# A change to a kernel

A Trainium2 kernel in Tile. Each change is traced through the code before it is run; then its result is given, and at the end why.

## The inputs

From the reference program:

~~~python
D_MODEL = 1024
BATCH = 1
SEQ = 256
DEPTH = 1
HEAD_DIM = 64
HEADS_DIFF = 4
HEADS_MOBA = 8
N_HEADS_TOTAL = HEADS_DIFF + HEADS_MOBA
DIFF_WIDTH = HEADS_DIFF * 2 * HEAD_DIM
MOBA_WIDTH = HEADS_MOBA * HEAD_DIM
MIX_WIDTH = DIFF_WIDTH + MOBA_WIDTH
IN_PROJ_WIDTH = 3 * MIX_WIDTH
DIFF_Q_BLOCK = 128
MOBA_BLOCK = 256
MOBA_TOPK = 3
MOBA_Q_CHUNK = 16
NUM_BUCKETS = 32
MAX_DISTANCE = 2048
N_GROUPS = 4
EXPERTS_PER_GROUP = 8
N_EXPERTS = N_GROUPS * EXPERTS_PER_GROUP
EXPERTS_PER_TOKEN = 2
EXPERT_HIDDEN = 256
DISPATCH_CHUNK = 256
RMS_EPS = 1e-6
NEG_INF = -1e30
kernel_name = 'hybrid_diffattn_moba_hier_moe'
_drawn_inputs = setup_inputs
def setup_inputs(seed: int = 0) -> dict:
    key = jax.random.key(seed)
    ks = jax.random.split(key, 20)
    f32 = jnp.float32
    def nrm(k, shape, scale):
        return jax.random.normal(k, shape, f32) * scale
    def gain(k, shape):
        return 1.0 + 0.05 * jax.random.normal(k, shape, f32)
    return {
        'x': nrm(ks[0], (BATCH, SEQ, D_MODEL), 1.0),
        'norm1_g': gain(ks[1], (DEPTH, D_MODEL)),
        'w_in': nrm(ks[2], (DEPTH, D_MODEL, IN_PROJ_WIDTH), D_MODEL ** -0.5),
        'diff_q_g': gain(ks[3], (DEPTH, HEAD_DIM)),
        'diff_k_g': gain(ks[4], (DEPTH, HEAD_DIM)),
        'lambda_q1': nrm(ks[5], (DEPTH, HEAD_DIM), 0.1),
        'lambda_k1': nrm(ks[6], (DEPTH, HEAD_DIM), 0.1),
        'lambda_q2': nrm(ks[7], (DEPTH, HEAD_DIM), 0.1),
        'lambda_k2': nrm(ks[8], (DEPTH, HEAD_DIM), 0.1),
        'diff_sub_g': gain(ks[9], (DEPTH, 2 * HEAD_DIM)),
        'moba_q_g': gain(ks[10], (DEPTH, HEAD_DIM)),
        'moba_k_g': gain(ks[11], (DEPTH, HEAD_DIM)),
        'rel_bias': nrm(ks[12], (NUM_BUCKETS, N_HEADS_TOTAL), 0.5),
        'w_out': nrm(ks[13], (DEPTH, MIX_WIDTH, D_MODEL), MIX_WIDTH ** -0.5),
        'norm2_g': gain(ks[14], (DEPTH, D_MODEL)),
        'router_group': nrm(ks[15], (DEPTH, D_MODEL, N_GROUPS), D_MODEL ** -0.5),
        'router_expert': nrm(ks[16], (DEPTH, N_GROUPS, D_MODEL, EXPERTS_PER_GROUP), D_MODEL ** -0.5),
        'w_gate': nrm(ks[17], (DEPTH, N_EXPERTS, D_MODEL, EXPERT_HIDDEN), D_MODEL ** -0.5),
        'w_up': nrm(ks[18], (DEPTH, N_EXPERTS, D_MODEL, EXPERT_HIDDEN), D_MODEL ** -0.5),
        'w_down': nrm(ks[19], (DEPTH, N_EXPERTS, EXPERT_HIDDEN, D_MODEL), EXPERT_HIDDEN ** -0.5),
    }
def setup_inputs(seed=0):
    import zlib
    import numpy as np
    out = dict(_drawn_inputs(seed))
    spreads = {}
    factors = {'lambda_q1': 8.0, 'moba_q_g': 3.675, 'moba_k_g': 3.434}
    for name, (base, spread) in spreads.items():
        noise = np.random.default_rng([zlib.crc32(name.encode()), seed]).standard_normal(out[name].shape)
        drawn = base * np.exp(spread * noise) if base else spread * noise
        out[name] = __import__('jax').numpy.asarray(drawn.astype(out[name].dtype))
    for name, factor in factors.items():
        out[name] = (out[name] * factor).astype(out[name].dtype)
    return out
~~~

## The kernel

This version passes the check below. Parts that the changes do not touch are left out, as marked.

~~~python
from contextlib import ExitStack
import numpy as np
import concourse.bass as bass
import concourse.tile as tile
from concourse import mybir
from concourse._compat import with_exitstack
F32 = mybir.dt.float32
F32R = mybir.dt.float32r
BF16 = mybir.dt.bfloat16
I32 = mybir.dt.int32
U32 = mybir.dt.uint32
AF = mybir.ActivationFunctionType
ALU = mybir.AluOpType
AX = mybir.AxisListType
PSUM = bass.MemoryType.PSUM
DRAM = bass.MemoryType.DRAM
P = 128
S = 256
D = 1024
NC = S // P
KC = D // P
HD = 64
E = 32
HID = 256
CAP = 32
EPS = 1e-6
LAMBDA_INIT = 0.8 - 0.6 * float(np.exp(-0.3 * 0))
RING = 16
SPLIT = 4
LATE, LATE2 = 4, 2
SLOTS = RING + LATE + LATE2
CUTS = (0,256,512,768,896,1024)
OVER_E = 28
ROWS_Q = 4
A_COLS = {}
_n = 0
for _name, _w in (("ident", P), ("g1", KC), ("gq", 2), ("gk", 2), ("sub", 1), ("g2", KC), ("g2p", KC),
                  ("iota", E), ("iota1", CAP), ("tri", P), ("router", KC * 40), ("lam", 4 * HD)):
    A_COLS[_name] = (_n, _n + _w)
    _n += _w
A_KEPT, A_LAM = A_COLS["tri"][0], A_COLS["lam"][0]
NB = 384
@with_exitstack
def hybrid_layer_kernel(ctx: ExitStack, tc: tile.TileContext, x, xt, w_in, w_out, w_gate, w_up, w_down, smalls, relb, out):
    nc = tc.nc
    ring = ctx.enter_context(tc.tile_pool(name="ring", bufs=RING))
    per = ctx.enter_context(tc.tile_pool(name="per", bufs=1))
    dram = ctx.enter_context(tc.tile_pool(name="dram", bufs=1, space=DRAM))
    sm = per.tile([P, A_KEPT], F32, name="sm")
    x2 = per.tile([P, NC, D], F32, name="x2")
    rstd = per.tile([P, NC], F32, name="rstd")
    neglam = per.tile([P, 1], F32, name="neglam")
    def col(name, i=None):
        a, b = A_COLS[name]
        return sm[:, a:b] if i is None else sm[:, a + i : a + i + 1]
    ident = col("ident")
# ... lines 57 to 59 left out
    zeros = per.tile([P, P], BF16, name="zeros")
    nc.vector.memset(zeros, 0.0)
    def rows4(w, r0, c0):
        return w[r0 : r0 + 512, c0 : c0 + 512].rearrange("(k p) f -> p k f", p=P)
# ... lines 64 to 67 left out
    for grp in range(2):
        for nh in range(2):
            units.append((rows4(w_out, grp * 512, nh * 512), 4, 1))
    place = {e: [0, 0, 0] for e in range(E)}
    def expert_unit(e, i):
        src = (w_gate, w_up, w_down)[i][e]
        place[e][i] = len(units)
        if i < 2:
            units.append((src.rearrange("(p k) f -> p k f", p=P), KC, 1))
        else:
            units.append((src.rearrange("(k p) f -> p k f", p=P), 2, 1))
    for e in range(E):
        expert_unit(e, 0)
# ... lines 81 to 86 left out
    units[0] = (*units[0][:2], 2)
    tiles = []
    early = {"units": 2}
    used = {"ring": [], "late": [], "late2": []}
    size = {"ring": RING, "late": LATE, "late2": LATE2}
    pools = {"ring": ring}
    LATE_AT = (30, 31, 32, 33)
    def home(j):
        if j >= 16 + SLOTS:
            return home(j - SLOTS)
        if j in LATE_AT:
            return "late"
        return "late2" if j >= 16 + RING + LATE else "ring"
    def fill(i, limit=len(units)):
        while len(tiles) < limit:
            j = len(tiles)
            h = home(j)
            if h not in pools:
                return
            cap = size[h] - (3 if h == "ring" and over_at - RING <= i < over_at else 0)
            if len(used[h]) >= cap and used[h][len(used[h]) - cap] >= i:
                return
            src, k, parts = units[j]
            t = pools[h].tile([P, 2048], F32, name=f"u{j}", tag=h)
            tv = t.rearrange("p (k f) -> p k f", k=k)
            for q in range(parts):
                if j == 0:
                    ks = slice(q * k // parts, (q + 1) * k // parts)
                    nc.sync.dma_start(tv[:, ks], src[:, ks])
                    xt_load(2, 4) if q == 0 else xt_load(4, 8)
                elif j < len(units) - 1:
                    nc.sync.dma_start(tv, src)
                else:
                    for a, b in zip(CUTS, CUTS[1:]):
                        nc.sync.dma_start(tv[:, :, a:b], src[:, :, a:b])
            tiles.append(t)
            used[h].append(j)
    def unit(i, low=None):
        fill(i if low is None else low, max(i + 1, early["units"]))
        return tiles[i]
    def rms_scale(ss, n, width, out_ap, pool):
        v = pool.tile([P, width], F32, name="rv", tag="rv", bufs=2)
        nc.vector.tensor_scalar(v, ss, 1.0 / n, EPS, op0=ALU.mult, op1=ALU.add)
        y0 = pool.tile([P, width], F32, name="ry", tag="ry", bufs=2)
        nc.scalar.activation(y0, v, AF.Ln)
        nc.scalar.activation(y0, y0, AF.Exp, scale=-0.5)
        t = pool.tile([P, width], F32, name="rt", tag="rt", bufs=2)
        nc.vector.tensor_tensor(t, y0, y0, op=ALU.mult)
        nc.vector.tensor_tensor(t, t, v, op=ALU.mult)
        nc.vector.tensor_scalar(t, t, -0.5, 1.5, op0=ALU.mult, op1=ALU.add)
        nc.vector.tensor_tensor(out_ap, y0, t, op=ALU.mult)
    def keep_warm(n, tag):
        if n:
            t = ps.tile([P, 512], F32, name="warm", tag=tag)
        for _ in range(n):
            nc.tensor.matmul(t, zeros, zeros.unsqueeze(1).broadcast_to([P, 4, P]), start=True, stop=True)
    mix = ExitStack()
    work = ExitStack()
    pm = work.enter_context(tc.tile_pool(name="pm", bufs=1, side="right"))
    ps = ctx.enter_context(tc.tile_pool(name="ps", bufs=2, space=PSUM))
    with ExitStack() as att:
        pq = att.enter_context(tc.tile_pool(name="pq", bufs=1))
        tiny = att.enter_context(tc.tile_pool(name="tiny", bufs=4))
        pa = att.enter_context(tc.tile_pool(name="pa", bufs=1))
        pw = att.enter_context(tc.tile_pool(name="pw", bufs=2))
        pd = att.enter_context(tc.tile_pool(name="pd", bufs=1))
        pb = att.enter_context(tc.tile_pool(name="pb", bufs=2))
        xhs = [p.tile([P, KC // 2, S], F32R, name="xh") for p in (pd, pm)]
        xls = [p.tile([P, KC // 2, S], F32R, name="xl") for p in (pd, pm)]
        qT = pq.tile([P, 4, S], F32, name="qT")
        kT = pq.tile([P, 4, S], F32, name="kT")
        rb = pb.tile([33, 12 + NB], F32, name="rb", tag="bias", bufs=3)
        rsb = pb.tile([12, NB], F32, name="rsb", tag="bias", bufs=3)
        rdr = dram.tile([12, NB], F32, name="rdr")
        gks = tiny.tile([P, 2], F32, name="gks", tag="gks", bufs=1)
        gsub = tiny.tile([P, 1], F32, name="gsub", tag="gsub", bufs=1)
        state = {}
        xts = [t.rearrange("p k t -> p (k t)") for t in (qT, kT)]
        def xt_load(a, b):
            half, j = divmod(a, KC // 2)
            nc.sync.dma_start(xts[half][:, j * S : (j + b - a) * S], xt[:, a * S : b * S])
        def x_split(k):
            half, j = divmod(k, KC // 2)
            src = xts[half][:, j * S : (j + 1) * S]
            h = xhs[half][:, j, :]
            nc.scalar.activation(h, src, AF.Copy, scale=col("g1", k))
            nc.vector.scalar_tensor_tensor(xls[half][:, j, :], src, col("g1", k), h.bitcast(F32),
                                           op0=ALU.mult, op1=ALU.subtract)
        def x_norm():
            for c in range(NC):
                sq = pa.tile([P, D], F32, name="sq", tag="vt")
                ss = tiny.tile([P, 1], F32, name="ss", tag="ss")
                nc.scalar.activation(sq, x2[:, c, :], AF.Square, accum_out=ss)
                rms_scale(ss, D, 1, rstd[:, c : c + 1], tiny)
        def scalars():
            lsc = tiny.tile([P, HD], F32, name="lsc", tag="lsc", bufs=1)
            ls = tiny.tile([P, 2], F32, name="ls", tag="ls", bufs=1)
            for i in range(2):
                a = i * 2 * HD
                nc.vector.tensor_tensor(lsc, lam[:, a : a + HD], lam[:, a + HD : a + 2 * HD], op=ALU.mult)
                nc.vector.tensor_reduce(ls[:, i : i + 1], lsc, axis=AX.X, op=ALU.add)
            nc.scalar.activation(ls, ls, AF.Exp)
            nc.vector.scalar_tensor_tensor(neglam, ls[:, 1:2], -LAMBDA_INIT, ls[:, 0:1], op0=ALU.add, op1=ALU.subtract)
            nc.vector.scalar_tensor_tensor(gks, col("gq"), HD**-0.5, col("gk"), op0=ALU.mult, op1=ALU.mult)
            nc.vector.tensor_scalar(gsub, col("sub"), 1.0 - LAMBDA_INIT, None, op0=ALU.mult)
        def bias_table():
            pb = ps.tile([P, 512], F32, name="pb", tag="tr")
            nc.tensor.matmul(pb[:12, :NB], rb[:, :12], rb[:, 12:], start=True, stop=True)
            nc.vector.tensor_copy(rsb, pb[:12, :NB])
            nc.sync.dma_start(rdr, rsb)
        def bias_loads():
            state["bias"] = [bias_tile(h0, nc.sync) for h0 in (0, 2, 4)]
        def bias_tile(h0, eng):
            t = pb.tile([P, 2, 256], F32, name="bias", tag="bias", bufs=3)
            src = bass.AP(tensor=rdr.tensor, offset=rdr.offset + h0 * NB, ap=[[1, P], [NB, 2], [1, 256]])
            eng.dma_start(t, src)
            return t
        def stage(u, k):
            raw = unit(u)[:, k * 512 : (k + 1) * 512]
            hi = pm.tile([P, 512], F32R, name="hi", tag="hi", bufs=SPLIT)
            lo = pm.tile([P, 512], F32R, name="lo", tag="lo", bufs=SPLIT)
            nc.scalar.activation(hi, raw, AF.Copy)
            (nc.gpsimd if u * 4 + k in (0,3,) else nc.vector).tensor_tensor(lo, raw, hi.bitcast(F32), op=ALU.subtract)
            return hi, lo
        def product_calls(hls, c, k0, first, last, pp, cols=slice(0, 512)):
            pp = pp[:, : cols.stop - cols.start]
            for kk, (hi, lo) in enumerate(hls):
                half, k = divmod(k0 + kk, KC // 2)
                ah = xhs[half][:, k, c * P : (c + 1) * P]
                al = xls[half][:, k, c * P : (c + 1) * P]
                for i, (a, w) in enumerate(((ah, hi), (al, hi), (ah, lo))):
                    yield lambda a=a, w=w, kk=kk, i=i: nc.tensor.matmul(
                        pp, a, w[:, cols], start=first and kk == 0 and i == 0, stop=last and kk == len(hls) - 1 and i == 2)
        def products(*args):
            for call in product_calls(*args):
                state["mm"] = call()
        def new_pp():
            return [ps.tile([P, 512], F32, name="pp", tag="pp") for _ in range(NC)]
        def post_qk(pps, g):
            ss = tiny.tile([P, NC, 8], F32, name="ssq", tag="ssq")
            raws = []
            for c in range(NC):
                raw = pb.tile([P, 8, HD], F32, name="qk", tag="qk", bufs=2)
# ... lines 230 to 234 left out
            for c in range(NC):
                sq = ps.tile([P, 512], F32, name="sq", tag="lg")
                nc.scalar.activation(sq, raws[c].rearrange("p h d -> p (h d)"), AF.Square)
                nc.vector.tensor_reduce(ss[:, c, :], sq.rearrange("p (h d) -> p h d", h=8), axis=AX.X, op=ALU.add)
            r = tiny.tile([P, NC, 8], F32, name="rq", tag="rq")
# ... lines 240 to 243 left out
        def heads_transposed(raws, dst, gscale):
            for c in range(NC):
                pt = ps.tile([P, 512], F32, name="pt", tag="tr")
                flat = raws[c].rearrange("p h d -> p (h d)")
                for j in range(4):
                    nc.tensor.transpose(pt[:, j * P : (j + 1) * P], flat[:, j * P : (j + 1) * P], ident)
                nc.scalar.activation(
                    dst[:, :, c * P : (c + 1) * P], pt.rearrange("p (j t) -> p j t", j=4), AF.Copy,
                    scale=1.0 if gscale is None else gscale)
        def post_v(pps):
            state["vt"] = dst = pa.tile([P, NC, 512], F32, name="vt", tag="vt")
            for c in range(NC):
                nc.scalar.activation(dst[:, c, :], pps[c], AF.Copy, scale=rstd[:, c : c + 1])
        def backward(ap):
            (ps_, pn), (_, n_) = ap.ap
            return bass.AP(tensor=ap.tensor, offset=ap.offset + n_ - 1, ap=[[ps_, pn], [-1, n_]])
        def step_a(g, hp):
            bt = state["bias"][hp // 2 if g == 0 else 2 + hp]
            lgs = [ps.tile([P, 512], F32, name="lg", tag="lg") for _ in range(2)]
            n = pw.tile([P, 2, 384], F32, name="n", tag="n", bufs=2)
# ... lines 264 to 270 left out
            for c in range(NC):
                nk = (c + 1) * P
                cs = slice(c * P, c * P + nk)
                mn = tiny.tile([P, 2], F32, name="mn", tag="mn")
                s = tiny.tile([P, 2], F32, name="s", tag="s")
# ... lines 276 to 281 left out
                rr = tiny.tile([P, 2], F32, name="rr", tag="rr")
# ... lines 283 to 286 left out
                else:
                    nc.vector.tensor_copy(state["rinv"][:, c, hp : hp + 1], rr[:, 0:1])
                    f = tiny.tile([P, 1], F32, name="f", tag="f")
                    nc.vector.scalar_tensor_tensor(f, s[:, 0:1], neglam, rr[:, 1:2], op0=ALU.mult, op1=ALU.mult)
                    nc.vector.scalar_tensor_tensor(n[:, 0, cs], n[:, 1, cs], f, n[:, 0, cs], op0=ALU.mult, op1=ALU.add)
        def step_b(g, hp):
            for m in range(1 if g == 0 else 2):
                pt = ps.tile([P, 512], F32, name="pt", tag="tr")
                for i in range(3):
                    nc.tensor.transpose(pt[:, i * P : (i + 1) * P], state[("n", g, hp)][:, m, i * P : (i + 1) * P], ident)
                w = pw.tile([P, 384], F32, name="wT", tag="wT", bufs=4)
                if m == 0:
                    nc.scalar.activation(w, pt[:, :384], AF.Copy)
                else:
                    nc.vector.tensor_copy(w, pt[:, :384])
                state[("wT", g, hp, m)] = w
        def step_c(g, hp):
# ... lines 304 to 310 left out
            at = ps.tile([P, 512], F32, name="at", tag="av")
# ... lines 312 to 321 left out
        def begin():
            state["av"] = [ps.tile([P, 512], F32, name="av", tag="av") for _ in range(NC)]
            state["rinv"] = tiny.tile([P, NC, 4], F32, name="rinv", tag="rinv")
        def finish():
            r = state["rinv"]
            r2 = tiny.tile([P, NC, 4], F32, name="r2", tag="r2")
            ss = tiny.tile([P, NC, 4], F32, name="ssa", tag="ssa")
            yt = pa.tile([P, NC, 512], F32, name="y", tag="vt")
# ... lines 330 to 336 left out
                nc.vector.tensor_reduce(ss[:, c, :], state["av"][c].rearrange("p (h d) -> p h d", h=4), axis=AX.X, op=ALU.add)
# ... lines 338 to 341 left out
        def transposed():
            for c in range(NC):
                flat = state["y"][c].rearrange("p h d -> p (h d)")
                pt = ps.tile([P, 512], F32, name="pt", tag="tr")
                for j in range(4):
                    nc.tensor.transpose(pt[:, j * P : (j + 1) * P], flat[:, j * P : (j + 1) * P], ident)
                pv = pt.rearrange("p (j t) -> p j t", j=4)
                h = xhs[0][:, :, c * P : (c + 1) * P]
                l = xls[0][:, :, c * P : (c + 1) * P]
                nc.scalar.activation(h, pv, AF.Copy, scale=gsub)
                nc.vector.scalar_tensor_tensor(l, pv, gsub, h.bitcast(F32), op0=ALU.mult, op1=ALU.subtract)
# ... lines 353 to 361 left out
        lam = pw.tile([P, 2, 384], F32, name="n", tag="n", bufs=2).rearrange("p m t -> p (m t)")[:, : 4 * HD]
        nc.sync.dma_start(lam, smalls[:, A_LAM : A_LAM + 4 * HD])
        def all_units():
            early["units"] = len(units)
        def attention(g, hp):
            return lambda: step_a(g, hp), lambda: step_b(g, hp), lambda: step_c(g, hp)
        (a0, b0, c0), (a1, b1, c1), (a2, b2, c2), (a3, b3, c3) = [attention(0, hp) for hp in range(4)]
        (d0, e0, f0), (d1, e1, f1), (d2, e2, f2), (d3, e3, f3) = [attention(1, hp) for hp in range(4)]
        def more_bias():
            state["bias"].append(bias_tile(2 * len(state["bias"]), nc.gpsimd))
# ... lines 372 to 379 left out
        def staged(i):
            for j in range(2 * i + SPLIT - 2, 2 * i + SPLIT):
                if j < 64:
                    ahead.append(stage(j // 4, j % 4))
            return [ahead.pop(0) for _ in range(2)]
# ... lines 385 to 410 left out
        for nh in range(2):
# ... lines 412 to 421 left out
    pools["late"] = ctx.enter_context(tc.tile_pool(name="late", bufs=LATE, reuse_waits="tile"))
    xq = ctx.enter_context(tc.tile_pool(name="xq", bufs=1, reuse_waits="tile"))
    x2q = xq.tile([P, NC, KC, P], F32, name="x2q")
    rt = ctx.enter_context(tc.tile_pool(name="rt", bufs=1, reuse_waits="tile"))
    ss2 = rt.tile([P, NC, 3], F32, name="ss2")
    xr = mix.enter_context(tc.tile_pool(name="xr", bufs=1, reuse_waits="tile"))
    tr = xr.tile([P, A_LAM - A_KEPT], F32, name="tr")
    nc.gpsimd.dma_start(tr, smalls[:, A_KEPT:A_LAM])
    tri = xr.tile([P, P], BF16, name="tri")
# ... lines 431 to 434 left out
    pls = [ps.tile([P, 512], F32, name="pl", tag="lg") for _ in range(NC)]
    sel = [{} for _ in range(NC)]
    def small(name, w, dt=F32, pool=None, tag=None, bufs=2):
        return (pool or rt).tile([P, w], dt, name=name, tag=tag or name, bufs=bufs)
    def added(c, n0, n, pp):
        for h in range(0, n, 256):
            dst = x2[:, c, n0 + h : n0 + h + 256]
            nc.vector.tensor_tensor(dst, dst, pp[:, h : h + 256], op=ALU.add)
            a = (n0 + h) // KC
            nc.gpsimd.tensor_copy(x2q[:, c, :, a : a + 256 // KC], dst.rearrange("t (p k) -> t k p", k=KC))
    def turned(c, n0, n, m):
        calls, xTs = [], []
        for h in range(n // m):
            pt = ps.tile([P, 512], F32, name="pt", tag="tr")[:, :m]
            src = x2[:, c, n0 + h * m : n0 + (h + 1) * m]
            dst = xr.tile([P, 2, P], F32, name="xT", tag="xT", bufs=3)
            def call(j, src=src, pt=pt, dst=dst, h=h):
                r = nc.tensor.transpose(pt[:, j * P : (j + 1) * P], src[:, j * P : (j + 1) * P], ident)
                if j == m // P - 1:
                    flat = dst.rearrange("p j t -> p (j t)")[:, :m]
                    if h == 1:
                        nc.vector.tensor_copy(flat, pt)
                    else:
                        nc.scalar.activation(flat, pt, AF.Copy)
                return r
# ... lines 460 to 463 left out
    def routed(c, n0, xTs):
        for j, (xT, i) in enumerate(xTs):
            k = n0 // P + j
            yield lambda k=k, xT=xT, i=i: nc.tensor.matmul(
                pls[c][:, :40], xT[:, i, :], rw[:, k, :], start=k == 0, stop=k == KC - 1)
    def squared(c, n0, n, pp, part):
        nc.scalar.activation(pp[:, :n], x2[:, c, n0 : n0 + n], AF.Square, accum_out=ss2[:, c, part : part + 1])
    def in_order(*calls):
        for call in calls:
            with tc.issue_after(state["mm"].ins):
                state["mm"] = call()
    def select(c):
        pl, d = pls[c], sel[c]
        gm, gi, pen = small("gm", 8), small("gi", 8, U32, xr), small("pen", 4, F32, xr)
        Lm, em, ei = small("Lm", E, F32, None, "t32", 3), small("em", 8), small("ei", 8, U32, xr)
        oh, mb = small("oh", 2 * E, BF16).rearrange("p (i e) -> p i e", i=2), small("mb", E, F32, None, "t32", 3)
        nc.vector.max(gm, pl[:, 32:40])
        nc.vector.max_index(gi, gm, pl[:, 32:40])
        nc.vector.tensor_tensor(pen, gi[:, 0:1].broadcast_to([P, 4]), col("iota")[:, 0:4], op=ALU.not_equal)
        nc.vector.scalar_tensor_tensor(
            Lm.rearrange("p (g e) -> p g e", g=4), pen.unsqueeze(2).broadcast_to([P, 4, 8]), -1.0e30,
            pl[:, 0:32].rearrange("p (g e) -> p g e", g=4), op0=ALU.mult, op1=ALU.add)
        nc.vector.max(em, Lm)
        nc.vector.max_index(ei, em, Lm)
        nc.vector.tensor_tensor(oh, ei[:, 0:2].unsqueeze(2).broadcast_to([P, 2, E]),
                                col("iota").unsqueeze(1).broadcast_to([P, 2, E]), op=ALU.is_equal)
        d["oh"] = oh
        prk = pl[:, 64 : 64 + E]
        in_order(*[lambda c2=c2, i=i: nc.tensor.matmul(
            prk, tri if c2 == c else ones, sel[c2]["oh"][:, i, :], start=c2 == 0 and i == 0, stop=c2 == c and i == 1)
            for c2 in range(c + 1) for i in range(2)])
        nc.vector.tensor_tensor(mb, oh[:, 0, :], oh[:, 1, :], op=ALU.add)
        nc.vector.scalar_tensor_tensor(R1[:, c, :], prk, 1.0, mb, op0=ALU.add, op1=ALU.mult)
        d.update(gm=gm, em=em)
    def token_scale(c):
        sst = small("sst", 1)
        nc.vector.tensor_tensor(sst, ss2[:, c, 0:1], ss2[:, c, 1:2], op=ALU.add)
        if c == 1:
            nc.vector.tensor_tensor(sst, sst, ss2[:, c, 2:3], op=ALU.add)
        rms_scale(sst, D, 1, rstd[:, c : c + 1], rt)
    def weights(c):
        r2, d = rstd[:, c : c + 1], sel[c]
        gm, em, oh = d["gm"], d["em"], d["oh"]
        ngm, gs, ge, ee, w1, w2 = (small(n, w, F32, ew) for n, w in (
            ("ngm", 2), ("gs", 1), ("ge", 4), ("ee", 1), ("w1", 1), ("w2", 1)))
        wa = small("wa", E, F32, None, "t32", 3)
        nc.vector.scalar_tensor_tensor(ngm[:, 0:1], gm[:, 0:1], -1.0, r2, op0=ALU.mult, op1=ALU.mult)
        nc.vector.scalar_tensor_tensor(ngm[:, 1:2], em[:, 0:1], -1.0, r2, op0=ALU.mult, op1=ALU.mult)
        nc.scalar.activation(ge, pls[c][:, 32:36], AF.Exp, bias=ngm[:, 0:1], scale=r2, accum_out=gs)
        nc.scalar.activation(ee, em[:, 1:2], AF.Exp, bias=ngm[:, 1:2], scale=r2)
        nc.vector.tensor_scalar(w1, ee, 1.0, gs, op0=ALU.add, op1=ALU.mult)
        nc.vector.reciprocal(w1, w1)
        nc.vector.tensor_tensor(w2, w1, ee, op=ALU.mult)
        nc.vector.tensor_scalar(wa, oh[:, 1, :], w2, None, op0=ALU.mult)
        nc.vector.scalar_tensor_tensor(W[:, c, :], oh[:, 0, :], w1, wa, op0=ALU.mult, op1=ALU.add)
    u = 16
    G = 4
    x2p = x2.rearrange("t c (p k) -> t c k p", k=KC)
    g2p = A_COLS["g2p"][0]
    def places(g, c):
        p = ew.tile([P, G, CAP], F32, name="Pm", tag="Pm", bufs=2)
        r = R1[:, c, g * G : (g + 1) * G].unsqueeze(2).broadcast_to([P, G, CAP])
        it = col("iota1").unsqueeze(1).broadcast_to([P, G, CAP])
        nc.vector.tensor_tensor(p, r, it, op=ALU.is_equal)
        ps_ = ew.tile([P, G * CAP], F32, name="Ps", tag="Ps", bufs=2)
        state["ps"] = nc.vector.tensor_scalar(ps_, p.rearrange("p g s -> p (g s)"), rstd[:, c : c + 1], None, op0=ALU.mult)
        return p, ps_
    def gathered(st, q4, pg, a, b):
        state["xe"] = nc.vector.tensor_tensor(
            st["xe"][:, q4 * 4 : q4 * 4 + 4, a:b], pg.rearrange("p (j t) -> p j t", j=4)[:, :, a:b],
            sm[:, g2p + q4 * 4 : g2p + q4 * 4 + 4].unsqueeze(2).broadcast_to([P, 4, b - a]), op=ALU.mult)
    def prep(g):
        st = {"g": g}
        st["P"] = [places(g, c) for c in range(NC)]
        st["xe"] = ew.tile([P, KC, G * CAP], F32, name="xe", tag="xe", bufs=1)
        for q4 in range(2):
            pg = ps.tile([P, 512], F32, name="pg", tag="tr")
            for j in range(4):
                for c in range(NC):
                    pe(nc.tensor.matmul(pg[:, j * P : (j + 1) * P], x2q[:, c, q4 * 4 + j, :], st["P"][c][1],
                                        start=c == 0, stop=c == NC - 1))
            gathered(st, q4, pg, 0, P)
        return st
    def weighted(st):
        g = st["g"]
        pt = ps.tile([P, 512], F32, name="ptr", tag="tr")
        for c in range(NC):
            q = st["P"][c][1].rearrange("p (g s) -> p g s", g=G)
            nc.vector.tensor_tensor(q, st["P"][c][0],
                                    W[:, c, g * G : (g + 1) * G].unsqueeze(2).broadcast_to([P, G, CAP]), op=ALU.mult)
            pe(nc.tensor.transpose(pt[:, c * P : (c + 1) * P], q.rearrange("p g s -> p (g s)"), ident))
        if g < E // G - 1:
            st["pT"] = ex.tile([P, S], F32, name="pT", tag="pT")
            st["o"] = ex.tile([P, D], F32, name="oG", tag="oG")
        else:
            t = pools["late"].tile([P, 2048], F32, name="oL", tag="late")
            st["o"], st["pT"] = t[:, :D], t[:, D : D + S]
        nc.scalar.activation(st["pT"], pt[:, :S], AF.Copy)
    def pe(call):
        state["mm"] = tc.keep_in_program_order(call)
    def half(e, st, i, low):
        j0 = (e % G) * CAP
        t = unit(place[e][i], low)
        wv = t.rearrange("p (k f) -> p k f", k=KC)
        pg = ps.tile([P, 512], F32, name="pgu", tag="pp")
        for r in range(KC // ROWS_Q):
            for q in range(ROWS_Q):
                k = q * (KC // ROWS_Q) + r
                pe(nc.tensor.matmul(pg[q * CAP : (q + 1) * CAP, :HID], st["xe"][:, k, j0 : j0 + CAP], wv[:, k, :],
                                    start=r == 0, stop=r == KC // ROWS_Q - 1, tile_position=(0, q * CAP)))
        return t, pg
    def gate(e, st):
        t, pg = half(e, st, 0, place[e - 1][0] if e else None)
        st["parts"] = t
        nc.scalar.activation(t[:, :HID], pg[:, :HID], AF.Copy)
        return t
    def up(e, st, t):
        _, pg = half(e, st, 1, place[e][0])
        nc.vector.tensor_copy(t[:, HID : 2 * HID], pg[:, :HID])
    def folded(t):
        pt = ps.tile([P, 512], F32, name="ptr", tag="tr")
        for j in range(4):
            pe(nc.tensor.transpose(pt[:, j * P : (j + 1) * P], t[:, j * P : (j + 1) * P], ident))
        parts = pt.rearrange("p (j q s) -> p j s q", j=4, q=ROWS_Q)
        gu = ew.tile([P, 4, CAP], F32, name="gu", tag="gu", bufs=1)
        nc.vector.tensor_reduce(gu[:, :2], parts[:, :2], axis=AX.X, op=ALU.add)
        nc.scalar.activation(gu[:, :2], gu[:, :2], AF.Silu)
        nc.vector.tensor_reduce(gu[:, 2:], parts[:, 2:], axis=AX.X, op=ALU.add)
        hT = ew.tile([P, 2, CAP], F32, name="hT", tag="hT", bufs=2)
        nc.vector.tensor_tensor(hT, gu[:, :2], gu[:, 2:], op=ALU.mult)
        return hT
    def warmed(n, tag):
        t = ps.tile([P, 512], F32, name="warm", tag=tag)
        for _ in range(n):
            pe(nc.tensor.matmul(t, zeros, zeros.unsqueeze(1).broadcast_to([P, 4, P]), start=True, stop=True))
    def down(e, st, hT, low):
        j0 = (e % G) * CAP
        dv = unit(place[e][2], low).rearrange("p (c n) -> p c n", c=2)
        pd = ps.tile([P, 512], F32, name="pd", tag="tr")
        for c in range(2):
            for j in range(4):
                pe(nc.tensor.matmul(pd[j * 32 : (j + 1) * 32, :256], hT[:, c, :], dv[:, c, j * 256 : (j + 1) * 256],
                                    start=c == 0, stop=c == 1, tile_position=(0, j * 32)))
        for j in range(4):
            dst = st["o"][j0 : j0 + CAP, j * 256 : (j + 1) * 256]
            if j % 2 == 0:
                nc.scalar.activation(dst, pd[j * 32 : (j + 1) * 32, :256], AF.Copy)
            else:
                nc.vector.tensor_copy(dst, pd[j * 32 : (j + 1) * 32, :256])
    y = []
    def combined(st, c, nh):
        pe(nc.tensor.matmul(y[c][nh], st["pT"][:, c * P : (c + 1) * P], st["o"][:, nh * 512 : (nh + 1) * 512],
                            start=st["g"] == 0, stop=st["g"] == E // G - 2))
        if st["g"] == E // G - 2:
            dst = x2[:, c, nh * 512 : (nh + 1) * 512]
            nc.vector.tensor_tensor(dst, dst, y[c][nh], op=ALU.add)
    def combine(st):
        if not y:
            y.extend([ps.tile([P, 512], F32, name="y", tag=t) for t in ("lg", "av")] for _ in range(NC))
        for c in range(NC):
            for nh in range(2):
                combined(st, c, nh)
    def last(e, st, hT):
        j0 = (e % G) * CAP
        dv = unit(place[e][2]).rearrange("p (c n) -> p c n", c=2)
        def first(j):
            pd = ps.tile([P, 512], F32, name="pd", tag="pp")
            a, b = CUTS[j], CUTS[j + 1]
            for c in range(2):
                pe(nc.tensor.matmul(pd[j0 : j0 + CAP, : b - a], hT[:, c, :], dv[:, c, a:b],
                                    start=c == 0, stop=c == 1, tile_position=(0, j0)))
            nc.scalar.activation(st["o"][j0 : j0 + CAP, a:b], pd[j0 : j0 + CAP, : b - a], AF.Copy)
        first(0)
        for j in range(len(CUTS) - 1):
            if j < len(CUTS) - 2:
                first(j + 1)
            cs = slice(CUTS[j], CUTS[j + 1])
            w = CUTS[j + 1] - CUTS[j]
            for c in range(NC):
                py = ps.tile([P, 512], F32, name="py", tag="lg" if c == 0 else "av")
                pe(nc.tensor.matmul(py[:, :w], st["pT"][:, c * P : (c + 1) * P], st["o"][:, cs], start=True, stop=True))
                nc.vector.tensor_tensor(x2[:, c, cs], x2[:, c, cs], py[:, :w], op=ALU.add)
            nc.sync.dma_start(out[:, cs].rearrange("(c p) n -> p c n", p=P), x2[:, :, cs])
    def overflow():
        rv = nc.values_load(flag[0:1, 0:1], min_val=0, max_val=S)
        used["ring"] += [over_at - 1] * 3
        with tc.If(rv > CAP):
            tA = ring.tile([P, 2048], F32, name="tA", tag="ring")
            tW = ring.tile([P, 2048], F32, name="tW", tag="ring")
            tH = ring.tile([P, 2048], F32, name="tH", tag="ring")
            xT = tA.rearrange("p (k t) -> p k t", k=KC)
            xn = tW.rearrange("p (c k t) -> p c k t", c=NC, k=KC)
            for c in range(NC):
                nc.scalar.activation(xn[:, c], x2p[:, c], AF.Copy, scale=rstd[:, c : c + 1])
                for q4 in range(2):
                    pt = ps.tile([P, 512], F32, name="ptr", tag="tr")
                    for j in range(4):
                        nc.tensor.transpose(pt[:, j * P : (j + 1) * P], xn[:, c, q4 * 4 + j, :], ident)
                    nc.vector.tensor_tensor(
                        xT[:, q4 * 4 : q4 * 4 + 4, c * P : (c + 1) * P], pt.rearrange("p (j t) -> p j t", j=4),
                        sm[:, g2p + q4 * 4 : g2p + q4 * 4 + 4].unsqueeze(2).broadcast_to([P, 4, P]), op=ALU.mult)
            hv = tH[:, 0:512].rearrange("p (c t) -> p c t", c=2)
            sv = tH[:, 512:1024].rearrange("p (c t) -> p c t", c=2)
            wo = tH[:, 1024 : 1024 + NC * E].rearrange("p (c e) -> p c e", c=NC)
            wc = tH[:, 1152 : 1152 + NC]
            for c in range(NC):
                nc.vector.scalar_tensor_tensor(wo[:, c, :], R1[:, c, :], CAP + 0.5, W[:, c, :], op0=ALU.is_gt, op1=ALU.mult)
            with tc.For_i(0, E, 1) as ie:
                for i, wsrc in enumerate((w_gate, w_up)):
                    nc.sync.dma_start(tW.rearrange("p (k f) -> p k f", k=KC),
                                      wsrc[bass.ds(ie, 1)].rearrange("a (p k) f -> p (a k) f", p=P))
                    wv = tW.rearrange("p (k f) -> p k f", k=KC)
                    for c in range(2):
                        ph = ps.tile([P, 512], F32, name="ph", tag="pp")
                        for k in range(KC):
                            nc.tensor.matmul(ph[:, :S], wv[:, k, c * P : (c + 1) * P], xT[:, k, :], start=k == 0, stop=k == KC - 1)
                        if i == 0:
                            nc.scalar.activation(sv[:, c, :], ph[:, :S], AF.Silu)
                        else:
                            nc.vector.tensor_tensor(hv[:, c, :], sv[:, c, :], ph[:, :S], op=ALU.mult)
                nc.sync.dma_start(tW.rearrange("p (c n) -> p c n", c=2),
                                  w_down[bass.ds(ie, 1)].rearrange("a (c p) n -> p (a c) n", p=P))
                wv = tW.rearrange("p (c n) -> p c n", c=2)
                for c in range(NC):
                    nc.vector.tensor_copy(wc[:, c : c + 1], wo[:, c, bass.ds(ie, 1)])
                    for nh in range(2):
                        py = ps.tile([P, 512], F32, name="py", tag="tr")
                        for kc in range(2):
                            nc.tensor.matmul(py, hv[:, kc, c * P : (c + 1) * P], wv[:, kc, nh * 512 : (nh + 1) * 512],
                                             start=kc == 0, stop=kc == 1)
                        dst = x2[:, c, nh * 512 : (nh + 1) * 512]
                        nc.vector.scalar_tensor_tensor(dst, py, wc[:, c : c + 1], dst, op0=ALU.mult, op1=ALU.add)
    st = {"g": 0, "P": []}
    for nh, c in ((0, 1), (0, 0), (1, 0)):
        if (nh, c) != (0, 0):
            hls = [h for b in range(2) for h in staged(28 + nh * 2 + b)]
        pp = ps.tile([P, 512], F32, name="pp", tag="pp")
        products(hls, c, 4, True, True, pp)
        added(c, nh * 512, 512, pp)
        turn, xTs = turned(c, nh * 512, 512, 256)
        if nh == 0:
            for call in turn:
                call()
            squared(c, 0, 512, pp, 0)
            for call in routed(c, 0, xTs):
                call()
    ppa, ppb, *pgs = [ps.tile([P, 512], F32, name="pp", tag=t) for t in ("pp", "av", "av", "pp")]
    pa_, pb_ = [list(product_calls(hls, 1, 4, True, True, t, slice(n, n + 256))) for n, t in ((0, ppa), (256, ppb))]
    in_order(*pa_[:6], *turn[:2], *pa_[6:9], *turn[2:], *pa_[9:])
    added(1, 512, 256, ppa)
    squared(0, 512, 512, pp, 1)
    r0 = list(routed(0, 512, xTs))
    turna, xTa = turned(1, 512, 256, 256)
# ... lines 717 to 719 left out
    ew = ctx.enter_context(tc.tile_pool(name="ew", bufs=2, side="right", reuse_waits="tile"))
    ones = ew.tile([P, P], BF16, name="ones", bufs=1)
    nc.gpsimd.memset(ones, 1.0)
    W = ew.tile([P, NC, E], F32, name="W", bufs=1)
    R1 = ew.tile([P, NC, E], F32, name="R1", bufs=1)
    flag = ew.tile([P, 1], I32, name="flag", bufs=1)
    pools["late2"] = ctx.enter_context(tc.tile_pool(name="late2", bufs=LATE2, side="right", reuse_waits="tile"))
    fill(u)
    turnb, xTb = turned(1, 768, 256, 256)
    zrhs = zeros.unsqueeze(1).broadcast_to([P, 4, P])
    opened = [lambda t=t: nc.tensor.matmul(t, zeros, zrhs, start=True, stop=False) for t in pgs]
    in_order(opened[0], *routed(1, 512, xTa), *turnb, opened[1])
    squared(1, 512, 256, ppa, 1)
    select(0)
    in_order(*routed(1, 768, xTb))
    squared(1, 768, 256, ppb, 2)
    for c in range(NC):
        if c == 1:
            select(1)
        token_scale(c)
        st["P"].append(places(0, c))
        if c == 1:
            mix.close()
            ex = ctx.enter_context(tc.tile_pool(name="ex", bufs=1, reuse_waits="tile"))
            st["xe"] = ew.tile([P, KC, G * CAP], F32, name="xe", tag="xe", bufs=1)
        calls = [lambda k=k, c=c: nc.tensor.matmul(
            pgs[k // 4][:, k % 4 * P : k % 4 * P + P], x2q[:, c, k, :], st["P"][c][1],
            start=False, stop=c == 1 and k % 4 == 3) for k in range(KC)]
        if c == 0:
            in_order(*calls[:4])
            held = calls[4:]
        else:
            in_order(*held, *calls)
    for a, b in ((0, CAP), (CAP, G * CAP)):
        for q4 in range(2):
            gathered(st, q4, pgs[q4], a, b)
    t = gate(0, st)
    up(0, st, t)
    with tc.issue_after(state["ps"].ins):
        for c in range(NC):
            weights(c)
    pc = pls[1][:, 128 : 128 + E]
    for c in range(NC):
        for i in range(2):
            pe(nc.tensor.matmul(pc, ones, sel[c]["oh"][:, i, :], start=c == 0 and i == 0, stop=c == NC - 1 and i == 1))
    cm = small("cm", 1)
    with tc.issue_after(state["ps"].ins):
        nc.vector.tensor_reduce(cm, pc, axis=AX.X, op=ALU.max)
        nc.vector.tensor_copy(flag, cm)
    before, queue = None, []
    for e in range(1, E):
        g, i = divmod(e, G)
# ... lines 772 to 774 left out
        t = gate(e, st)
        queue.append((e - 1, old, folded(old_t)))
        if i == 2 and g > 0:
            combine(before)
        up(e, st, t)
        if i == G - 1 and g < E // G - 1:
            nxt = prep(g + 1)
        if i == 2:
            weighted(st)
        if e == E - 1:
            warmed(2, "lg")
        if e > 1:
            down(*queue.pop(0), place[e][0])
        if e == OVER_E:
            overflow()
    hT = folded(t)
    down(*queue.pop(0), place[E - 1][0])
    warmed(2, "lg")
    last(E - 1, st, hT)
_OUTS = [((1, 256, 1024), "float32")]
def _bucket_onehot():
    i = np.arange(NB)
    dist = i - 127
    n = np.maximum(dist, 0)
    nf = np.maximum(n, 1).astype(np.float64)
    large = 16 + (np.log(nf / 16) / np.log(2048 / 16) * 16 + 1e-9).astype(np.int64)
    b = np.where(n < 16, n, np.minimum(large, 31))
    oh = np.zeros((33, NB), np.float32)
    oh[b, i] = 1.0
    oh[:, dist < 0] = 0.0
    oh[32, dist < 0] = 1.0
    return oh
def _layout(inputs):
    a = {k: np.asarray(v) for k, v in inputs.items()}
    def pk(v):
        return v.reshape(KC, P).T
    def two(v):
        return np.concatenate([v, v])
    def rows(v):
        return np.broadcast_to(v[None, :], (P, v.shape[0]))
    idx = np.arange(P)
    parts = {
# ... lines 817 to 838 left out
def kernel(**inputs):
# ... lines 840 to 843 left out
    for name, a in _layout(inputs).items():
        a = np.ascontiguousarray(a)
        arrays[f"in_{name}_dram"] = a
        args.append(nc.dram_tensor(f"in_{name}_dram", a.shape, mybir.dt.from_np(a.dtype), kind="ExternalInput").ap())
    outs = []
    for i, (shape, dtype) in enumerate(_OUTS):
        outs.append(nc.dram_tensor(f"out_{i}_dram", shape, mybir.dt.from_np(np.dtype(dtype)), kind="ExternalOutput").ap())
# ... lines 851 to 855 left out
~~~

## The check

Each version is built for the chip and then run in the instruction-level simulator with its race detector on. The run must end, and the outputs must be finite and agree with the reference within bounds. A version can fail by a data race, a semaphore race, a deadlock, NaN or inf, wrong values, a read of memory that it has not written, or a refusal by the build. The simulator fills memory that was never written with NaN and refuses most reads of bytes that still belong to an earlier tile. Tile gives a tile its slot at its first write; tiles of one tag take their slots in the order in which the code first writes them, while other ready work may be reordered; a deadlock over slots is found when the kernel is built. The race detector takes semaphore waits and drains, with what follows from them, as order. Queue order serves between TensorE's matmuls and transposes, except in the row-tile case below; on another engine it does not order a compute instruction's write after an earlier compute instruction's read, whatever the distance. It also counts as data races, when nothing orders them, two engines on one PSUM bank and 32-partition quadrant, reads included; two matmuls from different row tiles of one tiling mode into one bank and quadrant; and two Pool instructions in which different Q7 cores both read or both write the same 16 partitions, the cores being counted from each operand's start partition. A wait on an engine's compute instruction covers its earlier compute instructions. Most reads of SBUF or PSUM bytes last written under another tensor's name are refused, padding included.

## Change 1, to the kernel above

~~~diff
--- before.py
+++ after.py
@@ -28,8 +28,9 @@
 RING = 16
 SPLIT = 4
 LATE, LATE2 = 4, 2
-SLOTS = RING + LATE + LATE2
-CUTS = (0,256,512,768,896,1024)
+SLOTS = RING + LATE + LATE2 + 1
+LATE3_AT = 16 + SLOTS - 1
+CUTS = ((0, 0, 1024), (1, 0, 512), (1, 512, 1024))
 OVER_E = 28
 ROWS_Q = 4
 A_COLS = {}
@@ -87,8 +88,8 @@
     units[0] = (*units[0][:2], 2)
     tiles = []
     early = {"units": 2}
-    used = {"ring": [], "late": [], "late2": []}
-    size = {"ring": RING, "late": LATE, "late2": LATE2}
+    used = {"ring": [], "late": [], "late2": [], "x2": []}
+    size = {"ring": RING, "late": LATE, "late2": LATE2, "x2": 1}
     pools = {"ring": ring}
     LATE_AT = (30, 31, 32, 33)
     def home(j):
@@ -96,6 +97,8 @@
             return home(j - SLOTS)
         if j in LATE_AT:
             return "late"
+        if j == LATE3_AT:
+            return "x2"
         return "late2" if j >= 16 + RING + LATE else "ring"
     def fill(i, limit=len(units)):
         while len(tiles) < limit:
@@ -107,7 +110,7 @@
             if len(used[h]) >= cap and used[h][len(used[h]) - cap] >= i:
                 return
             src, k, parts = units[j]
-            t = pools[h].tile([P, 2048], F32, name=f"u{j}", tag=h)
+            t = pools[h].tile([P, 2048], F32, name=f"u{j}", tag=h) if h != "x2" else pools[h]
             tv = t.rearrange("p (k f) -> p k f", k=k)
             for q in range(parts):
                 if j == 0:
@@ -117,8 +120,8 @@
                 elif j < len(units) - 1:
                     nc.sync.dma_start(tv, src)
                 else:
-                    for a, b in zip(CUTS, CUTS[1:]):
-                        nc.sync.dma_start(tv[:, :, a:b], src[:, :, a:b])
+                    for c, a, b in CUTS:
+                        nc.sync.dma_start(tv[:, c, a:b], src[:, c, a:b])
             tiles.append(t)
             used[h].append(j)
     def unit(i, low=None):
@@ -518,7 +521,8 @@
         nc.vector.scalar_tensor_tensor(W[:, c, :], oh[:, 0, :], w1, wa, op0=ALU.mult, op1=ALU.add)
     u = 16
     G = 4
-    x2p = x2.rearrange("t c (p k) -> t c k p", k=KC)
+    x2n = x2q.rearrange("t c k p -> t c p k")
+    CROSS = ((0, 0), (2, 0), (1, 1), (3, 1), (1, 0), (3, 0), (0, 1), (2, 1))
     g2p = A_COLS["g2p"][0]
     def places(g, c):
         p = ew.tile([P, G, CAP], F32, name="Pm", tag="Pm", bufs=2)
@@ -544,20 +548,30 @@
                                         start=c == 0, stop=c == NC - 1))
             gathered(st, q4, pg, 0, P)
         return st
+    def weighted_last(st):
+        t = pools["late"].tile([P, 2048], F32, name="oL", tag="late")
+        st["o"], st["pT"] = t[:, :D].rearrange("p (i n) -> p i n", i=G), t[:, D:].rearrange("p (i t) -> p i t", i=G)
+        for i in range(G):
+            pt = ps.tile([P, 512], F32, name="ptr", tag="tr")
+            for c in range(NC):
+                q = st["P"][c][1].rearrange("p (j s) -> p j s", j=G)
+                e = st["g"] * G + i
+                nc.vector.tensor_scalar(q, st["P"][c][0][:, i : i + 1, :].broadcast_to([P, G, CAP]),
+                                        W[:, c, e : e + 1], None, op0=ALU.mult)
+                pe(nc.tensor.transpose(pt[:, c * P : (c + 1) * P], q.rearrange("p j s -> p (j s)"), ident))
+            nc.scalar.activation(st["pT"][:, i, :], pt[:, :S], AF.Copy)
     def weighted(st):
         g = st["g"]
+        if g == E // G - 1:
+            return weighted_last(st)
         pt = ps.tile([P, 512], F32, name="ptr", tag="tr")
         for c in range(NC):
             q = st["P"][c][1].rearrange("p (g s) -> p g s", g=G)
             nc.vector.tensor_tensor(q, st["P"][c][0],
                                     W[:, c, g * G : (g + 1) * G].unsqueeze(2).broadcast_to([P, G, CAP]), op=ALU.mult)
             pe(nc.tensor.transpose(pt[:, c * P : (c + 1) * P], q.rearrange("p g s -> p (g s)"), ident))
-        if g < E // G - 1:
-            st["pT"] = ex.tile([P, S], F32, name="pT", tag="pT")
-            st["o"] = ex.tile([P, D], F32, name="oG", tag="oG")
-        else:
-            t = pools["late"].tile([P, 2048], F32, name="oL", tag="late")
-            st["o"], st["pT"] = t[:, :D], t[:, D : D + S]
+        st["pT"] = ex.tile([P, S], F32, name="pT", tag="pT")
+        st["o"] = ex.tile([P, D], F32, name="oG", tag="oG")
         nc.scalar.activation(st["pT"], pt[:, :S], AF.Copy)
     def pe(call):
         state["mm"] = tc.keep_in_program_order(call)
@@ -596,54 +610,63 @@
         t = ps.tile([P, 512], F32, name="warm", tag=tag)
         for _ in range(n):
             pe(nc.tensor.matmul(t, zeros, zeros.unsqueeze(1).broadcast_to([P, 4, P]), start=True, stop=True))
+    def down_product(hT, dv, pd, cs, js):
+        for c in cs:
+            for j in js:
+                pe(nc.tensor.matmul(pd[j * 32 : (j + 1) * 32, :256], hT[:, c, :], dv[:, c, j * 256 : (j + 1) * 256],
+                                    start=c == 0, stop=c == 1, tile_position=(0, j * 32)))
     def down(e, st, hT, low):
-        j0 = (e % G) * CAP
+        i = e % G
         dv = unit(place[e][2], low).rearrange("p (c n) -> p c n", c=2)
         pd = ps.tile([P, 512], F32, name="pd", tag="tr")
-        for c in range(2):
-            for j in range(4):
-                pe(nc.tensor.matmul(pd[j * 32 : (j + 1) * 32, :256], hT[:, c, :], dv[:, c, j * 256 : (j + 1) * 256],
-                                    start=c == 0, stop=c == 1, tile_position=(0, j * 32)))
+        down_product(hT, dv, pd, range(2), range(4))
+        if st["g"] == E // G - 1:
+            moved(st, i, pd, slice(0, P))
+            return
         for j in range(4):
-            dst = st["o"][j0 : j0 + CAP, j * 256 : (j + 1) * 256]
+            dst = st["o"][i * CAP : (i + 1) * CAP, j * 256 : (j + 1) * 256]
             if j % 2 == 0:
                 nc.scalar.activation(dst, pd[j * 32 : (j + 1) * 32, :256], AF.Copy)
             else:
                 nc.vector.tensor_copy(dst, pd[j * 32 : (j + 1) * 32, :256])
+    def moved(st, i, pd, rows):
+        nc.scalar.activation(st["o"][rows, i, :P], pd[rows, :P], AF.Copy)
+        nc.vector.tensor_copy(st["o"][rows, i, P:], pd[rows, P:256])
+    def spread(st, i, pairs):
+        for j, c in pairs:
+            r = slice(j * CAP, (j + 1) * CAP)
+            pe(nc.tensor.matmul(y[c][j // 2][:, j % 2 * 256 : j % 2 * 256 + 256], st["pT"][r, i, c * P : (c + 1) * P],
+                                st["o"][r, i, :], start=False, stop=i == G - 1, tile_position=(j * CAP, 0)))
     y = []
     def combined(st, c, nh):
         pe(nc.tensor.matmul(y[c][nh], st["pT"][:, c * P : (c + 1) * P], st["o"][:, nh * 512 : (nh + 1) * 512],
-                            start=st["g"] == 0, stop=st["g"] == E // G - 2))
-        if st["g"] == E // G - 2:
-            dst = x2[:, c, nh * 512 : (nh + 1) * 512]
-            nc.vector.tensor_tensor(dst, dst, y[c][nh], op=ALU.add)
+                            start=st["g"] == 0, stop=False))
     def combine(st):
         if not y:
             y.extend([ps.tile([P, 512], F32, name="y", tag=t) for t in ("lg", "av")] for _ in range(NC))
         for c in range(NC):
             for nh in range(2):
                 combined(st, c, nh)
-    def last(e, st, hT):
-        j0 = (e % G) * CAP
+    def residual(c, res):
+        for nh in range(2):
+            pe(nc.tensor.matmul(y[c][nh], ident, res[:, c, nh * 512 : (nh + 1) * 512], start=False, stop=False))
+    def last(e, st, hT, res):
         dv = unit(place[e][2]).rearrange("p (c n) -> p c n", c=2)
-        def first(j):
-            pd = ps.tile([P, 512], F32, name="pd", tag="pp")
-            a, b = CUTS[j], CUTS[j + 1]
-            for c in range(2):
-                pe(nc.tensor.matmul(pd[j0 : j0 + CAP, : b - a], hT[:, c, :], dv[:, c, a:b],
-                                    start=c == 0, stop=c == 1, tile_position=(0, j0)))
-            nc.scalar.activation(st["o"][j0 : j0 + CAP, a:b], pd[j0 : j0 + CAP, : b - a], AF.Copy)
-        first(0)
-        for j in range(len(CUTS) - 1):
-            if j < len(CUTS) - 2:
-                first(j + 1)
-            cs = slice(CUTS[j], CUTS[j + 1])
-            w = CUTS[j + 1] - CUTS[j]
-            for c in range(NC):
-                py = ps.tile([P, 512], F32, name="py", tag="lg" if c == 0 else "av")
-                pe(nc.tensor.matmul(py[:, :w], st["pT"][:, c * P : (c + 1) * P], st["o"][:, cs], start=True, stop=True))
-                nc.vector.tensor_tensor(x2[:, c, cs], x2[:, c, cs], py[:, :w], op=ALU.add)
-            nc.sync.dma_start(out[:, cs].rearrange("(c p) n -> p c n", p=P), x2[:, :, cs])
+        pd = ps.tile([P, 512], F32, name="pd", tag="tr")
+        down_product(hT, dv, pd, (0,), range(4))
+        warmed(2, "pp")
+        for nh in range(2):
+            down_product(hT, dv, pd, (1,), (2 * nh, 2 * nh + 1))
+            moved(st, G - 1, pd, slice(nh * 64, nh * 64 + 64))
+            j = 2 * nh
+            spread(st, G - 1, ((j, 0), (j + 1, 1), (j + 1, 0), (j, 1)))
+            n = nh * 512
+            for h in range(2):
+                a, b = (256 * h, 256 * (1 - h))
+                nc.scalar.activation(res[:, 0, n + a : n + a + 256], y[0][nh][:, a : a + 256], AF.Copy)
+                nc.vector.tensor_copy(res[:, 1, n + b : n + b + 256], y[1][nh][:, b : b + 256])
+            nc.scalar.dma_start(out[:P, n : n + 512], res[:, 0, n : n + 512])
+            nc.sync.dma_start(out[P:, n : n + 512], res[:, 1, n : n + 512])
     def overflow():
         rv = nc.values_load(flag[0:1, 0:1], min_val=0, max_val=S)
         used["ring"] += [over_at - 1] * 3
@@ -654,7 +677,7 @@
             xT = tA.rearrange("p (k t) -> p k t", k=KC)
             xn = tW.rearrange("p (c k t) -> p c k t", c=NC, k=KC)
             for c in range(NC):
-                nc.scalar.activation(xn[:, c], x2p[:, c], AF.Copy, scale=rstd[:, c : c + 1])
+                nc.scalar.activation(xn[:, c], x2q[:, c], AF.Copy, scale=rstd[:, c : c + 1])
                 for q4 in range(2):
                     pt = ps.tile([P, 512], F32, name="ptr", tag="tr")
                     for j in range(4):
@@ -691,8 +714,8 @@
                         for kc in range(2):
                             nc.tensor.matmul(py, hv[:, kc, c * P : (c + 1) * P], wv[:, kc, nh * 512 : (nh + 1) * 512],
                                              start=kc == 0, stop=kc == 1)
-                        dst = x2[:, c, nh * 512 : (nh + 1) * 512]
-                        nc.vector.scalar_tensor_tensor(dst, py, wc[:, c : c + 1], dst, op0=ALU.mult, op1=ALU.add)
+                        dst = x2n[:, c, nh * 64 : (nh + 1) * 64, :]
+                        nc.vector.scalar_tensor_tensor(dst, py.rearrange("t (p k) -> t p k", k=KC), wc[:, c : c + 1], dst, op0=ALU.mult, op1=ALU.add)
     st = {"g": 0, "P": []}
     for nh, c in ((0, 1), (0, 0), (1, 0)):
         if (nh, c) != (0, 0):
@@ -733,6 +756,8 @@
     select(0)
     in_order(*routed(1, 768, xTb))
     squared(1, 768, 256, ppb, 2)
+    pools["x2"] = x2.rearrange("p c n -> p (c n)")
+    fill(u)
     for c in range(NC):
         if c == 1:
             select(1)
@@ -782,15 +807,25 @@
         if i == 2:
             weighted(st)
         if e == E - 1:
-            warmed(2, "lg")
+            hT = folded(t)
         if e > 1:
             down(*queue.pop(0), place[e][0])
         if e == OVER_E:
             overflow()
-    hT = folded(t)
+        if e == E - 1:
+            rt_ = ring.tile([P, 2048], F32, name="res", tag="ring")
+            res = rt_.rearrange("p (c n) -> p c n", c=NC)
+            for c in range(NC):
+                for nh in range(2):
+                    nc.gpsimd.tensor_copy(res[:, c, nh * 512 : (nh + 1) * 512].rearrange("t (p k) -> t p k", k=KC),
+                                          x2n[:, c, nh * 64 : (nh + 1) * 64, :])
+    spread(st, 0, CROSS)
+    spread(st, 1, CROSS)
     down(*queue.pop(0), place[E - 1][0])
-    warmed(2, "lg")
-    last(E - 1, st, hT)
+    residual(0, res)
+    residual(1, res)
+    spread(st, 2, CROSS)
+    last(E - 1, st, hT, res)
 _OUTS = [((1, 256, 1024), "float32")]
 def _bucket_onehot():
     i = np.arange(NB)
~~~

### Trace

1. The diff, hunk by hunk.
- `SLOTS` becomes 23, `LATE3_AT` 38; `CUTS` becomes (c, a, b) triples.
- `used`, `size`, `home` and `fill` gain a one-slot home "x2", whose tile is `x2` itself; the last unit loads as three DMAs.
- `x2p` gives way to `x2n`, a view of `x2q`; `CROSS` lists eight (j, c) pairs.
- `weighted_last`: `oL` (tag "late") split into `o` and `pT`, each [128, 4, 256]; four "tr" tiles.
- `down` for group 7 calls `moved` (ScalarE and VectorE read `pd`).
- `spread`: K=32 matmuls at `tile_position=(j * CAP, 0)` into `y`.
- `combined` loses its stop and its add into `x2`.
- `residual`: identity matmuls into `y`. `last` is rewritten and stores from `res`.
- `overflow` reads and updates `x2q`.
- `pools["x2"]` is set and `fill(u)` called after the last `squared`.
- At e = 31 `folded(t)` moves ahead of `down`; `res` (tag "ring") is filled by GpSimd; new tail order.

2. Homes. `home(j)` folds by 23 for j ≥ 39. "late" gets 30–33, 53–56, 76–79, 99–102; "late2" gets 36, 37, 59, 60, and so on; "x2" gets 38, 61, 84, 107. Is `x2` still needed when unit 38 lands in it? The printed readers `x_norm`, `added`, `turned` and `squared` are traced before `pools["x2"] = ...`; the later ones (`x2p`, the add in `combined`, the update in `overflow`, the old `last`) are all removed. The DMA writes the same tile under the same name, so Tile tracks it after those reads. `x2` is [128, 2·1024] fp32, equal to a unit. Lines 717–719 and the unit order (lines 81–86) are left out. Nothing printed reads a stale `x2`.

3. Last unit. `tv` is [128, 2, 1024]; the cuts (0, 0:1024), (1, 0:512), (1, 512:1024) cover each element once.

4. `x2q` as the residual. `added` writes `x2q[t, c, k, p] = x2[t, c, 8p + k]`. The `res` copy pairs columns nh·512 + 8p + k with `x2n[:, c, nh*64 + p, k]`: for nh = 1, p = 0, k = 0 that is column 512 = 8·64. The overflow update uses the same mapping. The last `prep` (group 7) reads `x2q` at e = 27, the overflow writes it at e = 28, and the copy reads it at e = 31. All GpSimd operands are SBUF from partition 0, and the four copies fill all of `res` before `residual` reads it.

5. Early `folded(t)`. Trip e appends `hT` of e−1 and consumes e−2. At e = 31, `hT` 29 and 30 hold both slots (`bufs=2`) when `hT` 31 is written, so that write waits for the matmuls of `down(29)`. Is there a cycle? Those matmuls need `hT` 29, their unit and a "tr" slot. The "tr" order is `pt`30, `pt`31, `pd`29. `pt`30 frees after its two reduces into `gu`, which need only that `hT` 29 was written from the previous `gu`. None of this depends on the write of `hT` 31, so the wait resolves.

6. PSUM tags. `y` now holds both "lg" and both "av" slots from e = 6 to the end. Both `warmed(2, "lg")` calls and the `py` tiles of the old `last` are gone, `warmed` now uses "pp", and `overflow` uses only "tr" and "pp". No printed request for "lg" or "av" remains after the first `combine`.

7. Values of group 7. `q[t, j, s] = P[t, i, s] · W[t, 28 + i]` is repeated for all four j, so `pT[32j + s, i, t]` holds the same weights in each quadrant. `pd[32j + s, :256]` is output columns 256j onward for slot s, and `moved` copies it to the same partitions of `o[:, i, :]`. Pair (j, c) adds into `y[c][j // 2]` columns (j % 2)·256 onward, global column 256j. `CROSS` holds all eight pairs once. `weighted_last` runs at e = 30 before `down(28)`, so `o` exists at its first write. The `start=False` matmuls add, because group 0's `start=True` matmul wrote all 512 columns on 128 partitions and no later start hits those banks. The arithmetic matches.

8. `moved`. ScalarE reads `pd[rows, :P]` and VectorE reads `pd[rows, P:256]`: one bank, same quadrants. Both are accesses of two engines to one tile, and Tile serializes such a same-bank pair with a semaphore. The same tracking orders `moved` against the second `down_product` in `last`. This costs time but leaves no conflict.

9. `spread(st, 0, CROSS)` by hand. Each lhsT is 32 partitions × 128 columns, so each output covers all four quadrants.
- (0,0): row tile 0 → `y[0][0]` columns 0:256
- (2,0): row tile 64 → `y[0][1]` 0:256
- (1,1): row tile 32 → `y[1][0]` 256:512
- (3,1): row tile 96 → `y[1][1]` 256:512
- (1,0): row tile 32 → `y[0][0]` 256:512
- (3,0): row tile 96 → `y[0][1]` 256:512
- (0,1): row tile 0 → `y[1][0]` 0:256
- (2,1): row tile 64 → `y[1][1]` 0:256

Operand start partitions match the tile rows 0/32/64/96, which the Trainium skill, "TensorE: Matmul & The Clock Gate", gives as the legal positions. Each wave of four hits four different banks. Each `y` tile is [128, 512] fp32, exactly one 2 KiB bank, so the first and fifth matmuls write one bank and the same quadrants from row tiles 0 and 32 in the same 32-row mode. The pairs second/sixth, third/seventh and fourth/eighth do likewise.

10. Does anything order the first and the fifth? `pe` calls `tc.keep_in_program_order`, which fixes issue order; Tile gives two TensorE instructions queue order only. The Trainium skill, "PSUM — Partial Sum Buffer", states that different row tiles may not access one bank at the same time, that software must synchronize them, and that disjoint columns of a bank × quadrant still collide. The fifth matmul's inputs are `pT[32:64, 0]` and `o[32:64, 0]`, written at e = 30; no wait on them follows from the completion of the first matmul. No instruction of another engine touches `y[0][0]` between the two, so no semaphore chain links them. Spacing them four matmuls apart is still queue order, which the detector does not accept across row tiles. The tiled matmuls of `half` and `down` vary only the column position, so this case is new to the expert part. The pair is unordered on every schedule.

11. The rest of the tail. `spread(st, 1, ...)` and `spread(st, 2, ...)` repeat the conflict. In `last`, nh = 0 issues (0,0) and (1,0) into `y[0][0]` two apart, and (1,1) and (0,1) into `y[1][0]`. There both column halves of a bank carry `stop=True`; on the chip the last flag changes nothing, and any check on it is not visible in the printed lines. The output DMAs read `res` columns written just before, rows 0:128 and 128:256, covering `out` once. No pool grows.

12. Weighing. Slots, layouts and values close on printed lines, and no printed line forces a refusal or a slot deadlock, though the unit order is left out. One certain fault is the pair of matmuls from row tiles 0 and 32 into the bank of `y[0][0]`, first met in `spread(st, 0, CROSS)`. The forecast is a data race reported as a PSUM bank conflict.

Verdict before the run: it fails with a data race (chance of passing: 10 in 100).

### Result

The version failed with a data race.

~~~text
PsumBankConflict: PSUM bank conflict (core 0): PE WRITE(y_2050) and the earlier PE WRITE(y_2050) both use PSUM bank 7, partitions 0-31, and nothing orders them: the earlier instruction is PE instruction #1670 and engine PE is only synchronized with PE instructions through #1657. PSUM collision: two Tensor Engine matmuls from different row tiles (stationary operands at SBUF partitions 0 and 32, tiling mode 32x128) write the same PSUM bank quadrant (partitions 0-127 and 0-127) without ordering. The PE array runs different row tiles of one tiling mode concurrently; on trn2 this is NRT error 1004 (PSUM_COLLISION) at 4 or more fp32 columns per matmul and silently wrong sums at 1-2 columns.
Prior Instruction I-3702 :  PE Matmult out=[dt.float32@y_2050_set:[[512, 128], [1, 256]]] in=[dt.float32@oL_3608_set:[[2048, 32], [1, 256]], dt.float32@oL_3608_set+1024:[[2048, 32], [1, 128]]] start_tensor_calc=False stop_tensor_calc=False tile_size=(32, 128) tile_position=(0, 0) 
Current Instruction I-3706 :  PE Matmult out=[dt.float32@y_2050_set+256:[[512, 128], [1, 256]]] in=[dt.float32@oL_3608_set+65536:[[2048, 32], [1, 256]], dt.float32@oL_3608_set+66560:[[2048, 32], [1, 128]]] start_tensor_calc=False stop_tensor_calc=False tile_size=(32, 128) tile_position=(32, 0) 
~~~

## Trying a fix

Steps 9 and 10 found this fault. `spread(st, 0, CROSS)` issues I-3702 (#1670, row tile 0) and I-3706 (row tile 32) into `y_2050`, PSUM bank 7. They are four matmuls apart, while PE is synchronized only through #1657. Full-row matmuls over a zero-padded operand remove the row tiles in every `spread`.

~~~diff
--- before.py
+++ after.py
@@ -523,5 +523,4 @@
     G = 4
     x2n = x2q.rearrange("t c k p -> t c p k")
-    CROSS = ((0, 0), (2, 0), (1, 1), (3, 1), (1, 0), (3, 0), (0, 1), (2, 1))
     g2p = A_COLS["g2p"][0]
     def places(g, c):
@@ -551,5 +550,6 @@
     def weighted_last(st):
         t = pools["late"].tile([P, 2048], F32, name="oL", tag="late")
-        st["o"], st["pT"] = t[:, :D].rearrange("p (i n) -> p i n", i=G), t[:, D:].rearrange("p (i t) -> p i t", i=G)
+        st["o"], st["pT"] = t[:, :D], t[:, D:].rearrange("p (i t) -> p i t", i=G)
+        nc.vector.memset(st["o"], 0.0)
         for i in range(G):
             pt = ps.tile([P, 512], F32, name="ptr", tag="tr")
@@ -622,5 +622,5 @@
         down_product(hT, dv, pd, range(2), range(4))
         if st["g"] == E // G - 1:
-            moved(st, i, pd, slice(0, P))
+            moved(st, pd, range(4))
             return
         for j in range(4):
@@ -630,12 +630,17 @@
             else:
                 nc.vector.tensor_copy(dst, pd[j * 32 : (j + 1) * 32, :256])
-    def moved(st, i, pd, rows):
-        nc.scalar.activation(st["o"][rows, i, :P], pd[rows, :P], AF.Copy)
-        nc.vector.tensor_copy(st["o"][rows, i, P:], pd[rows, P:256])
-    def spread(st, i, pairs):
-        for j, c in pairs:
+    def moved(st, pd, js):
+        for j in js:
             r = slice(j * CAP, (j + 1) * CAP)
-            pe(nc.tensor.matmul(y[c][j // 2][:, j % 2 * 256 : j % 2 * 256 + 256], st["pT"][r, i, c * P : (c + 1) * P],
-                                st["o"][r, i, :], start=False, stop=i == G - 1, tile_position=(j * CAP, 0)))
+            dst = st["o"][r, j * 256 : (j + 1) * 256]
+            if j % 2 == 0:
+                nc.scalar.activation(dst, pd[r, :256], AF.Copy)
+            else:
+                nc.vector.tensor_copy(dst, pd[r, :256])
+    def spread(st, i, nhs):
+        for c in range(NC):
+            for nh in nhs:
+                pe(nc.tensor.matmul(y[c][nh], st["pT"][:, i, c * P : (c + 1) * P],
+                                    st["o"][:, nh * 512 : (nh + 1) * 512], start=False, stop=i == G - 1))
     y = []
     def combined(st, c, nh):
@@ -658,7 +663,6 @@
         for nh in range(2):
             down_product(hT, dv, pd, (1,), (2 * nh, 2 * nh + 1))
-            moved(st, G - 1, pd, slice(nh * 64, nh * 64 + 64))
-            j = 2 * nh
-            spread(st, G - 1, ((j, 0), (j + 1, 1), (j + 1, 0), (j, 1)))
+            moved(st, pd, (2 * nh, 2 * nh + 1))
+            spread(st, G - 1, (nh,))
             n = nh * 512
             for h in range(2):
@@ -809,4 +813,5 @@
         if e == E - 1:
             hT = folded(t)
+            spread(st, 0, range(2))
         if e > 1:
             down(*queue.pop(0), place[e][0])
@@ -820,10 +825,9 @@
                     nc.gpsimd.tensor_copy(res[:, c, nh * 512 : (nh + 1) * 512].rearrange("t (p k) -> t p k", k=KC),
                                           x2n[:, c, nh * 64 : (nh + 1) * 64, :])
-    spread(st, 0, CROSS)
-    spread(st, 1, CROSS)
+    spread(st, 1, range(2))
     down(*queue.pop(0), place[E - 1][0])
     residual(0, res)
     residual(1, res)
-    spread(st, 2, CROSS)
+    spread(st, 2, range(2))
     last(E - 1, st, hT, res)
 _OUTS = [((1, 256, 1024), "float32")]
~~~

Every write into `y` now contracts all 128 rows, so queue order suffices. `o` holds quadrant j at columns 256j, with zeros elsewhere from the memset, so the sums are unchanged; 1024 columns of `o` and 1024 of `pT` still fill `oL`. One `o` serves four experts, so each `spread` now precedes the next `moved`, and Tile orders that reuse. The memset becomes the first write of `oL`. A second fault hidden in the tail remains the main risk. Chance of passing: 77 in 100.

The patched version passed the check.

The run confirms that the patched version passes in the simulator; it was not run on a chip. The patch cures the fault: no matmul into `y` uses a row tile any more. It gives up the four row tiles of `spread` and the separate `o` slice per expert, so the `moved` of experts 29 to 31 now waits for the `spread` of the expert before it. The printed code shows no other place to mend. The new `moved` and the earlier `spread(st, 0, ...)` were not tested alone.

## Why change 1 failed

The rule is in the message and in the Trainium skill, "PSUM — Partial Sum Buffer": different row tiles may not use one bank at once, and software must synchronize them. With 256 columns per matmul a chip would be exposed to error 1004 (not run). Before the change each matmul into `y` contracted all 128 rows, so there were no row tiles and queue order was enough.

The trace in hindsight. The forecast was right, by the real cause. Steps 9 and 10 decided it. Step 2 rested on left-out lines (unit order, lines 717–719) and said so. The patched version leaves the "x2" home and the early `folded(t)` alone, so the open question of step 2 closes in the simulator, and the answer of step 5 holds there. It rewrites `moved`, so the form that step 8 judged is not in it. The build accepted the two `stop=True` halves of step 11; their run-time effect was not reached, and the patched version stops once per bank. The repeat conflict in `last` is gone there too.

To carry over. When a change adds matmuls whose `tile_position` varies in the row, list the output bank and quadrants of each one. Two row tiles of one tiling mode that share a bank and quadrant need a semaphore wait or an explicit drain between them, or the sharing removed, as with separate PSUM tiles or one full-row matmul over a zero-padded operand in their place; disjoint columns and spacing in the queue do not order them.
